# A change to a kernel

A Trainium2 kernel in Tile. Each change is traced through the code before it is run; then its result is given, and at the end why.

## The inputs

From the reference program:

~~~python
D_MODEL = 1024
BATCH = 1
SEQ = 4096
DEPTH = 1
D_MIX = D_MODEL
D_ATTN = D_MIX // 2
D_POOL = D_MIX - D_ATTN
HEAD_DIM = 64
N_Q_HEADS = D_ATTN // HEAD_DIM
N_KV_HEADS = 2
Q_PER_KV = N_Q_HEADS // N_KV_HEADS
D_KV = N_KV_HEADS * HEAD_DIM
WINDOW = 128
BLOCK = 128
N_BUCKETS = 32
MAX_DISTANCE = 128
POOL_WINDOWS = (2, 4, 8, 16)
N_POOL_GROUPS = len(POOL_WINDOWS)
POOL_GROUP = D_POOL // N_POOL_GROUPS
D_IN = 2 * D_ATTN + 2 * D_KV + 2 * D_POOL
EPS = 1e-6
NEG = -1e30
kernel_name = "hymba_bidir_swa_pool_hybrid"
_drawn_inputs = setup_inputs
def setup_inputs(seed: int = 0) -> dict:
    key = jax.random.key(seed)
    ks = jax.random.split(key, 10)
    f32 = jnp.float32
    x = jax.random.normal(ks[0], (BATCH, SEQ, D_MODEL), f32)
    pre_norm_g = 1.0 + 0.05 * jax.random.normal(ks[1], (DEPTH, D_MODEL), f32)
    w_in = jax.random.normal(ks[2], (DEPTH, D_MODEL, D_IN), f32) * D_MODEL ** -0.5
    rel_bias = 0.5 * jax.random.normal(ks[3], (N_BUCKETS, N_Q_HEADS), f32)
    attn_sink = 0.5 * jax.random.normal(ks[4], (DEPTH, N_Q_HEADS), f32)
    pool_w = jax.random.normal(ks[5], (DEPTH, N_POOL_GROUPS, POOL_GROUP, POOL_GROUP), f32) * POOL_GROUP ** -0.5
    pool_scale = 1.0 + 0.1 * jax.random.normal(ks[6], (DEPTH, D_POOL), f32)
    w_out = jax.random.normal(ks[7], (DEPTH, D_MIX, D_MODEL), f32) * D_MIX ** -0.5
    post_norm_g = 1.0 + 0.05 * jax.random.normal(ks[8], (DEPTH, D_MODEL), f32)
    return {"x": x, "pre_norm_g": pre_norm_g, "w_in": w_in, "rel_bias": rel_bias,
            "attn_sink": attn_sink, "pool_w": pool_w, "pool_scale": pool_scale,
            "w_out": w_out, "post_norm_g": post_norm_g}
def setup_inputs(seed=0):
    import zlib
    import numpy as np
    out = dict(_drawn_inputs(seed))
    spreads = {}
    factors = {'attn_sink': 8.0}
    for name, (base, spread) in spreads.items():
        noise = np.random.default_rng([zlib.crc32(name.encode()), seed]).standard_normal(out[name].shape)
        drawn = base * np.exp(spread * noise) if base else spread * noise
        out[name] = __import__('jax').numpy.asarray(drawn.astype(out[name].dtype))
    for name, factor in factors.items():
        out[name] = (out[name] * factor).astype(out[name].dtype)
    return out
~~~

## The kernel

This version passes the check below. Parts that the changes do not touch are left out, as marked.

~~~python
from contextlib import ExitStack
import numpy as np
import concourse.bass as bass
import concourse.tile as tile
from concourse import mybir
from concourse._compat import with_exitstack
F32 = mybir.dt.float32
F16 = mybir.dt.float16
BF16 = mybir.dt.bfloat16
I32 = mybir.dt.int32
AF = mybir.ActivationFunctionType
ALU = mybir.AluOpType
PSUM = bass.MemoryType.PSUM
DRAM = bass.MemoryType.DRAM
P = 128
S = 4096
D = 1024
KT = D // P
T = 512
NM = S // T
NB = S // P
# ... lines 22 to 27 stand in the diff
W_BUFS = 6
EPS = 1e-6
NEG = -1e30
NF = 4 * P
FR = 32
A_GP, A_GA, A_U = 0, 4, 8
B_K, B_V, B_Q = 0, 1, 2
SB = 12
O11, O12, O21, O22, OT1, OT2, OT4, OT3 = range(8)
HK = KT // 2
UT = 2 * P
NU = S // UT
H_SCALE = 2.0**9
HALF = 2 * P
X_SQ = 1.0 / (D**0.5 * H_SCALE)
W_SCALE = 2.0**14
QKV_EVAC = 2.0**-13
UP_EVAC = 2.0**-35
GA_SCALE = 2.0**-35
P_SCALE = 2.0**14
@with_exitstack
def hybrid_layer(ctx: ExitStack, tc, io, out):
    nc = tc.nc
    ctx.enter_context(nc.allow_low_precision("float16 pairs that carry a float32"))
    const = ctx.enter_context(tc.tile_pool(name="const", bufs=1))
    comm = ctx.enter_context(tc.tile_pool(name="comm", bufs=2))
    dram = ctx.enter_context(tc.tile_pool(name="dram", bufs=1, space=DRAM))
    gemm = ctx.enter_context(tc.tile_pool(name="gemm", bufs=1, space=PSUM))
    banks = [0]
    def bank(name):
        banks[0] += 1
        return gemm.tile([P, T], F32, name=name, tag=f"acc{banks[0] % 3}")
    g_pre = const.tile([P, KT], F32, name="g_pre")
    nc.sync.dma_start(g_pre, io["g_pre"])
# ... lines 62 to 65 left out
    xt = const.tile([P, 3, 2, 2, HK, HALF], F16, name="xt")
    raw16 = raw.rearrange("p s d -> p (s d)").bitcast(F16)
# ... lines 68 to 78 left out
    cga = const.tile([P, 2], F32, name="cga")
# ... lines 80 to 88 left out
    x_scr = dram.tile([NU, P, 2, 2, HK, HALF], F16, name="x_scr")
# ... lines 90 to 92 left out
    w_scr = dram.tile([8, P, 2, HK, 512], F16, name="w_scr")
    wb_scr = dram.tile([2, P, 2, D], F16, name="wb_scr")
    wq_scr = dram.tile([8, P, 2, 2, 512], F16, name="wq_scr")
    y_scr = dram.tile([NM, 2, P, 2, 2, HK, HALF], F16, name="y_scr")
    def scale_pow(dst, n2, floor, top, op=ALU.add):
# ... lines 98 to 117 left out
    with ExitStack() as actx:
        pa = actx.enter_context(tc.tile_pool(name="pa", bufs=2))
        pa1 = actx.enter_context(tc.tile_pool(name="pa1", bufs=1))
        psa = actx.enter_context(tc.tile_pool(name="psa", bufs=2, space=PSUM))
# ... lines 122 to 125 left out
        wa = pa1.tile([P, 3, 2, 7 * HK, HALF], F16, name="wa")
# ... lines 127 to 131 left out
        raw_free, c_free = list(range(W_BUFS)), list(range(8))
        def c_get():
            return c_free.pop(0)
# ... lines 135 to 137 left out
        def due(t, fn, *args):
            plan.append((t, len(plan), fn, args))
# ... lines 140 to 144 left out
        def x_square(b, eng=None, src=None):
            junk = pa.tile([P, D], BF16, name=f"jk{b}", tag="sq")
            m, i = divmod(b, BPM)
            if i == 0:
                rs_t[m] = pa.tile([P, 2, BPM], F32, name=f"ssq{m}", tag="ssq")
            acc = rs_t[m][:, 0, i : i + 1]
            src = ybig[:, b] if src is None else src
            if eng is None:
                nc.scalar.activation(junk, src, AF.Square, scale=X_SQ, accum_out=acc)
            else:
                eng.tensor_tensor_reduce(
                    out=junk, in0=src, in1=src, scale=X_SQ**2, scalar=0.0,
                    op0=ALU.mult, op1=ALU.add, accum_out=acc,
                )
        def x_scale(m, i, n=1):
            s, r = rs_t[m][:, 0, i : i + n], rs_t[m][:, 1, i : i + n]
            nc.gpsimd.tensor_scalar(
                out=s, in0=s, scalar1=D * EPS * X_SQ**2, scalar2=None, op0=ALU.add
# ... lines 163 to 166 left out
        def x_pair(b):
            return (
                cbig[:, 2 * b : 2 * b + 2].rearrange("p a d -> p (a d)").bitcast(F16)
# ... lines 170 to 182 left out
        def x_turn(b):
            h, i = divmod(b, 2)
# ... lines 185 to 195 left out
        PLACE = {
# ... lines 197 to 202 left out
        def x_nat_square(b):
            x_square(b, None, xn_t.pop(b))
        def rs_row(m):
            nc.sync.dma_start(rs_scr[m].rearrange("(b p) -> p b", p=P), rs_t[m][:, 1])
        def rs_spread(m):
            rb_t[m] = pa1.tile([P, T], F32, name=f"rb{m}", tag="rb")
# ... lines 209 to 213 left out
        def y_load(m, i):
            h, s = divmod(i, 2)
# ... lines 216 to 235 left out
        def x_sum(name, eng=nc.vector):
            o, a, b, op = {
                "S1": (Y22, Y21, Y22, ALU.add), "S3": (Y21, Y11, Y21, ALU.subtract),
# ... lines 239 to 250 left out
        gb = g_pre.rearrange("p (k o) -> p k o", o=1).to_broadcast([P, KT, P])
        def raw_get(key):
            w_t[key] = raw_free.pop(0)
# ... lines 254 to 262 left out
        def raw_put(key):
            if w_t[key] >= W_BUFS:
                i = 2 * (w_t.pop(key) - W_BUFS)
                c_free.extend((i, i + 1))
                return
            raw_free.append(w_t.pop(key))
            if raw_wait:
                raw_load(*raw_wait.pop(0))
# ... lines 271 to 284 left out
        def w_fold_act(si, part):
            for k in range(4 * part, 4 * part + 4):
# ... lines 287 to 291 left out
        def u_prod(j, half):
            wt = raw_of(("u", j))
            pp = psa.tile([P, 4, P], F32, name=f"wup{j}_{half}", tag="wup", bufs=3)
# ... lines 295 to 300 left out
        def u_fold(j, half):
            if half == 0:
                w_t[A_U + j] = w_t.pop(("u", j))
            ks = slice(half * 4, half * 4 + 4)
            nc.vector.tensor_tensor(
                out=raw_k(A_U + j)[:, ks, :], in0=w_t.pop(("up", j, half)), in1=gb[:, ks, :],
                op=ALU.mult,
            )
        def w_square_raw(si):
            t = pa.tile([P, 2, T], F32, name=f"sq{si}", tag="gp", bufs=3)
# ... lines 311 to 314 left out
        def w_norm_raw(si, of):
# ... lines 316 to 318 left out
            sq = sq_t.pop(si)
            for k in range(KT):
                nc.tensor.matmul(
                    n2_t[of][:, 0 if first else 1], gg[:, k, :], sq[:, k, :],
                    start=(k == 0 and first), stop=(k == KT - 1), skip_group_check=True,
# ... lines 324 to 334 left out
        def w_scale(si):
            scale_pow(sc[:, si : si + 1], n2_t.pop(si), 1e-20, W_SCALE)
        def pair_scale(s1):
            n2 = n2_t.pop(s1)
# ... lines 339 to 359 left out
        def gate_scale():
            nc.vector.tensor_reduce(
                out=cga[:, 0:1], in_=sc[:, A_GA : A_GA + 4], axis=mybir.AxisListType.X, op=ALU.min
            )
            nc.vector.reciprocal(cga[:, 1:2], cga[:, 0:1])
            nc.vector.tensor_scalar(
                out=cga[:, 0:1], in0=cga[:, 0:1], scalar1=GA_SCALE, scalar2=None, op0=ALU.mult
            )
        def w_place(si, a):
            g, r = divmod(si, 4)
            n, c = divmod(r, 2)
# ... lines 371 to 379 left out
        def t_sums(s1, eng=nc.vector):
# ... lines 381 to 391 left out
        def t_place(s1, i, a):
            g, c = divmod(s1, 4)
# ... lines 394 to 411 left out
        def wb_high(j):
            s = raw_get(("wb", j)).bitcast(F16).rearrange("p (a d) -> p a d", a=2)
# ... lines 414 to 422 left out
        def wb_store(j):
            nc.sync.dma_start(wb_scr[j], w_t.pop(("wbs", j)))
            raw_put(("wb", j))
        def wb_load():
            assert sorted(raw_free) == list(range(W_BUFS))
# ... lines 428 to 438 left out
        def q_get(key):
            s = raw_get(key).bitcast(F16).rearrange("p (a d) -> p a d", a=2)
# ... lines 441 to 455 left out
        def q_store(c, g):
            s = w_t.pop(("qo", c, g, "o"))
            for i, slot in enumerate(((0, 1), (2, 3), (7, 6), (5, 4))[g]):
# ... lines 459 to 473 left out
        def row_prod():
            row_t["p"] = psa.tile([NH, 512], F32, name="fp", tag="wup", bufs=3)
# ... lines 476 to 528 left out
        def bias_head(h):
            nc.vector.scalar_tensor_tensor(
                out=bias[:, h, :], in0=bias[:, h, :], scalar=invc[:, h : h + 1], in1=row_t["m"],
                op0=ALU.mult, op1=ALU.add,
            )
        out_t = {}
        def out_scales():
            nc.vector.tensor_tensor(
                out=rowsc[:, 0:4], in0=cga[:, 1:2].to_broadcast([P, 4]),
# ... lines 538 to 561 left out
        def out_sigma():
            scale_pow(sigma, n2_t.pop("out"), 1e-36, W_SCALE)
# ... lines 564 to 594 left out
        def wo_pair(o):
            return raw_of(("p", o)).bitcast(F16).rearrange("p (a d) -> p a d", a=2)
# ... lines 597 to 618 left out
        def u_tile(m, n):
            if (m, n) not in u_t:
                u_t[m, n] = pa.tile([P, 2, T + 16], F32, name=f"u{m}_{n}", tag="u", bufs=3)
            return u_t[m, n]
        def g_tile(m, n):
            if (m, n) not in g_t:
                g_t[m, n] = pa.tile([P, 2, T], F32, name=f"gp{m}_{n}", tag="gp", bufs=3)
            return g_t[m, n]
        def ga_tile(*key):
            if key not in s_t:
                s_t[key] = pa.tile(
                    [P, T], F32, name="sga" + "_".join(map(str, key)), tag="ga", bufs=2
                )
            return s_t[key]
        def plain_dest(si):
            if si >= A_GA:
                return ga_tile(0, si)
            n, c = divmod(si, 2)
            return g_tile(0, n)[:, c]
        def silu(si):
            nc.scalar.activation(
                plain_dest(si), acc_t.pop((0, si)), AF.Silu, scale=cg[:, si : si + 1]
            )
        def ga_store0(j):
            s = s_t.pop((0, A_GA + j))
# ... lines 644 to 647 left out
        def u_keep0(j):
            n, c = divmod(j, 2)
            nc.scalar.copy(u_tile(0, n)[:, c, 8 : 8 + T], acc_t.pop((0, A_U + j)))
# ... lines 651 to 660 left out
        def pool_tile(m, j):
            w = 2 << j
            n, c = divmod(j, 2)
            u = u_t[m, n][:, c]
            cur, n = u, T + 16
            for lv in range(j + 1):
                n -= 1 << lv
                nxt = pa.tile([P, T + 16], F32, name=f"ws{m}_{j}_{lv}", tag="ws")
                nc.vector.tensor_tensor(
                    out=nxt[:, :n], in0=cur[:, :n], in1=cur[:, (1 << lv) : (1 << lv) + n],
                    op=ALU.add,
# ... lines 672 to 683 left out
            if m == NM - 1 and j > 1:
                t = pa.tile([P, D], F32, name=f"yt{m}_{j}", tag="xn")[:, :T]
            else:
                t = pa.tile([P, T], F32, name=f"yt{m}_{j}", tag="yt")
# ... lines 688 to 692 left out
        def pool_gate(m, j):
            n, c = divmod(j, 2)
# ... lines 695 to 699 left out
        def pool_store(m, j):
            nc.sync.dma_start(
                yp_scr[m * BPM : (m + 1) * BPM, :, j].rearrange("b p t -> p b t"),
                yt_t.pop((m, j)).rearrange("p (b t) -> p b t", b=BPM),
# ... lines 704 to 713 left out
        def warm_up():
            junk = psa.tile([P, 512], F32, name="warm", tag="wup", bufs=3)
            for n in range(6):
                nc.tensor.matmul(junk, ones16, gg[:, :4], start=(n == 0), stop=(n == 5))
        def weight(si, a, k, slot=None):
            g, r = divmod(si, 4)
            n, c = divmod(r, 2)
            s, kk = divmod(k, HK)
            return wa[:, g, a, (2 * n + s) * HK + kk, c * P : (c + 1) * P]
        def mm_block(si, i):
            if i == 0:
                acc_t[0, si] = bank(f"gp0_{si}")
            h, b = divmod(i, 2)
            n = 0
            for terms in (((0, 0), (0, 1)), ((1, 0),)):
                for k in range(KT):
                    for wi, xi in terms:
                        nc.tensor.matmul(
# ... lines 732 to 734 left out
                            skip_group_check=True,
                        )
                        n += 1
        def mm(si):
            acc = acc_t[0, si] = bank(f"a0_{si}")
            a3, n = acc.rearrange("p (h t) -> p h t", h=2), 0
# ... lines 741 to 762 left out
        QU, QP, QG = 2, 0, 1
# ... lines 764 to 768 left out
        def product(m, op, q):
            name, slot, what = STEPS[op]
            if what == "p1":
                acc_t[m, q, "a"] = gemm.tile([P, 2, HALF], F32, name=f"ch{m}_{q}", tag=f"acc{q}")
            elif what == "c11":
                acc_t[m, q, "b"] = psa.tile(
                    [P, 2, HALF], F32, name=f"pb{m}_{q}", tag="wup", bufs=3
                )
            elif what == "c22":
                acc_t[m, q, "a"] = gemm.tile([P, 2, HALF], F32, name=f"cl{m}_{q}", tag=f"acc{q}")
            acc = acc_t[m, q, "b" if what == "c11" else "a"]
            fresh = what in ("p1", "c11", "c22")
            cp, w, _ = PLACE[name]
            x = couple(m, cp)[:, w]
            n = 0
            for k in range(HK):
                for wi, xi in ((0, 0), (1, 0), (0, 1)):
                    for c in range(2):
                        nc.tensor.matmul(
                            acc[:, c], wa[:, q, wi, slot * HK + k, c * P : (c + 1) * P], x[:, xi, k, :],
                            start=(fresh and n == 0), stop=(n > 3 * 2 * HK - 3),
                            skip_group_check=True,
                        )
                        n += 1
        def flat(acc):
            return acc.rearrange("p c t -> p (c t)")
# ... lines 795 to 797 left out
        def dest(m, q, n, h):
            hs = slice(HALF * h, HALF * h + HALF)
            if q == QU:
                return u_tile(m, n)[:, :, 8 + HALF * h : 8 + HALF * h + HALF]
            if q == QP:
                return g_tile(m, n)[:, :, hs]
            return ga_tile(m, n, h).rearrange("p (c t) -> p c t", c=2)
        def join(m, q, b, part, n, h):
            c = cbig[:, c_t[m, q, part]].rearrange("p (c t) -> p c t", c=2)
            nc.vector.tensor_tensor(
                out=dest(m, q, n, h) if q == QU else c, in0=acc_t[m, q, b], in1=c, op=ALU.add
            )
            if q == QU:
                c_free.append(c_t.pop((m, q, part)))
# ... lines 812 to 817 left out
        def gates(m, q, part, n, h):
            silus(m, q, n, h, cbig[:, c_t[m, q, part]].rearrange("p (c t) -> p c t", c=2))
            c_free.append(c_t.pop((m, q, part)))
# ... lines 821 to 825 left out
        def plain_ga(m, n, h):
            ga_bank[n, h] = acc = (
                psa.tile([P, 2, HALF], F32, name=f"pg{n}{h}", tag="wup", bufs=3) if n
                else gemm.tile([P, 2, HALF], F32, name=f"pg{n}{h}", tag=f"acc{QG}")
            )
            i = 0
            for w in range(2):
                x = couple(m, "XW"[h])[:, w]
                for k in range(HK):
                    for wi, xi in ((0, 0), (1, 0), (0, 1)):
                        for c in range(2):
                            nc.tensor.matmul(
                                acc[:, c],
                                wa[:, QG, wi, (2 * n + w) * HK + k, c * P : (c + 1) * P],
                                x[:, xi, k, :], start=(i == 0), stop=(i > 3 * 2 * KT - 3),
                                skip_group_check=True,
# ... lines 842 to 845 left out
        def ga_store(m, n, h):
            s = s_t.pop((m, n, h))
# ... lines 848 to 853 left out
        def after(m, op, q, t):
# ... lines 855 to 864 left out
            else:
                part = {"c11": "p1", "c22": "u4", "c21": "u2"}[what]
                due(t, join, m, q, "b" if what == "c11" else "a", part, n, h)
                if q != QU:
                    due(t + 0.8, gates, m, q, part, n, h)
# ... lines 870 to 893 left out
        for b, (s, c, h, l) in enumerate(
# ... lines 895 to 931 left out
        def pair_split(s1, t):
# ... lines 933 to 935 left out
            for i, si in enumerate((s1, s1 + 2)):
# ... lines 937 to 963 left out
        for half in range(2):
# ... lines 965 to 969 left out
        for half in range(2):
# ... lines 971 to 1013 left out
        def x_loads(m, *ts):
            for i, (a, b) in enumerate(ts):
# ... lines 1016 to 1030 left out
        for i, name in enumerate(("S1", "S3", "S2", "S4")):
# ... lines 1032 to 1044 left out
        def macro_x(m, t, op, s21, s4, s3, ys):
# ... lines 1046 to 1056 left out
            for y, d in zip((0, 3, 1, 2), ys):
# ... lines 1058 to 1065 left out
            for i, name in enumerate(("S1", "S3", "S2", "S4")):
# ... lines 1067 to 1099 left out
        def q_pair(c, m, d, sums, *parts):
# ... lines 1101 to 1103 left out
            for t, si, part in ((3.4, s1, 0), (6.0, s1, 1), (8.6, s2, 0), (11.2, s2, 1)):
                at_(m, d + t, w_fold_act, si, part)
# ... lines 1106 to 1111 left out
            for g, (mm, h) in enumerate(parts):
# ... lines 1113 to 1122 left out
        for k, (m, a, b) in enumerate((
# ... lines 1124 to 1144 left out
        for m in range(1, NM):
# ... lines 1146 to 1165 left out
            for i in range(7):
                for c, q in enumerate(quads):
# ... lines 1168 to 1170 left out
        with tc.manual_schedule(engines={E.PE, E.DVE, E.Activation, E.Pool, E.SP}):
            for t, n, fn, args in sorted(plan, key=lambda s: s[:2]):
                fn(*args)
    pb = ctx.enter_context(tc.tile_pool(name="pb", bufs=2, reuse_waits="tile"))
    pb1 = ctx.enter_context(tc.tile_pool(name="pb1", bufs=1, reuse_waits="tile"))
    ps_s = ctx.enter_context(tc.tile_pool(name="ps_s", bufs=1, space=PSUM, reuse_waits="tile"))
    ps_o = ctx.enter_context(tc.tile_pool(name="ps_o", bufs=1, space=PSUM, reuse_waits="tile"))
    wo = {
        o: pb1.tile([P, 2, HK, 512], F16, name=f"wo{o}")
# ... lines 1180 to 1183 left out
    k_all = pb1.tile([P, 2, RK], F16, name="k_all")
    wq_b = pb1.tile([P, 3, 2, 2, HK, P], F16, name="wq_b")
    p_all = pb1.tile([P, 4, 3 * P], F32, name="p_all")
    q_t, v_t = {}, {}
    def rb(b):
        return NB - 1 - b
    def ru(u):
        return NU - 1 - u
# ... lines 1192 to 1195 left out
    def x_half(u):
        m, h = divmod(ru(u), 2)
# ... lines 1198 to 1211 left out
    def split_h(dst_h, acc):
        nc.scalar.mul(dst_h, acc, QKV_EVAC)
    def split_l(dst_h, dst_l, acc):
        nc.vector.scalar_tensor_tensor(
            out=dst_l, in0=acc, scalar=QKV_EVAC, in1=dst_h, op0=ALU.mult, op1=ALU.subtract
        )
    def project_t(acc, j, x):
        n = 0
        for k in range(KT):
            for w, a in ((0, 0), (1, 0), (0, 1)):
                nc.tensor.matmul(
                    acc, wkv[:, w, j, k, :], x[:, k // HK, a, k % HK, :], start=(n == 0),
# ... lines 1224 to 1226 left out
    pt, p_t, s_t, nm_t, den_t, rd_t, pn_t = {}, {}, {}, {}, {}, {}, {}
    def keys(b):
        return [kb for kb in range(3) if 0 <= rb(b) - 1 + kb < NB]
    plan = []
    def due(t, fn, *args):
        plan.append((t, len(plan), fn, args))
    s_bank = [ps_s.tile([P, 2, 512], F32, name=f"s{i}") for i in range(2)]
    def scores(b, half):
        u, tl = b // 2, rb(b) % 2 * P
        kbs = keys(b)
        first = (rb(b) - 1 + kbs[0]) * P
        if 0 < b < NB - 2:
            parts = [(QR * r, QR, QR * r, QR * r + NK) for r in range(P // QR)]
        else:
            parts = [(0, P, 0, len(kbs) * P)]
        s_t[b, half] = s_bank
        for jj in range(2):
            for n, (qi, ki) in enumerate(((0, 0), (1, 0), (0, 1))):
                for r0, nr, lo, hi in parts:
                    k0 = (first + lo) % RK
                    cut = min(hi, lo + RK - k0)
                    for c0, c1, kc in ((lo, cut, k0), (cut, hi, 0)):
                        for gg in range(2 * (c1 > c0)):
                            a = slice(64 * gg, 64 * gg + 64)
                            nc.tensor.matmul(
                                s_bank[jj][r0 : r0 + nr, gg, c0:c1],
                                q_t[u, half][a, qi, jj, tl + r0 : tl + r0 + nr],
                                k_all[a, ki, kc : kc + c1 - c0], start=(n == 0 and c0 == lo),
                                stop=(n == 2 and c1 == hi), skip_group_check=True,
                            )
    def logits(b, half, i):
        kbs = keys(b)
        nk, lo, j0 = len(kbs) * P, kbs[0] * P, 2 * half
        if i == 0:
            nm_t[b, half] = pb.tile([P, 4], F32, name=f"nm{b}_{half}", tag="nm")
            den_t[b, half] = pb.tile([P, 4], F32, name=f"den{b}_{half}", tag="den")
            rd_t[b, half] = pb.tile([P, 2, 4], F32, name=f"rd{b}_{half}", tag="rd")
            p_t[b, half] = p_all
        jj, gg = divmod(i, 2)
        hh, h = 2 * gg + jj, 4 * gg + j0 + jj
        nc.vector.tensor_tensor_reduce(
            out=p_t[b, half][:, hh, :nk], in0=s_t[b, half][jj][:, gg, :nk],
            in1=bias[:, h, lo : lo + nk], scale=negc[:, h : h + 1], scalar=nsink[:, h : h + 1],
            op0=ALU.add, op1=ALU.min, accum_out=nm_t[b, half][:, hh : hh + 1],
        )
    def exps(b, half, i):
        nk = len(keys(b)) * P
        jj, gg = divmod(i, 2)
# ... lines 1275 to 1280 left out
    def sinks(b, half):
        nc.vector.tensor_tensor(
            out=rd_t[b, half][:, 1].rearrange("p (g j) -> p g j", g=2),
            in0=nm_t[b, half].rearrange("p (g j) -> p g j", g=2),
            in1=nsink.rearrange("p (g j) -> p g j", g=2)[:, :, 2 * half : 2 * half + 2],
            op=ALU.subtract,
        )
    def sink_exps(b, half):
        es = rd_t[b, half][:, 1]
        nc.scalar.activation(es, es, AF.Exp)
    def denominators(b, half):
        den, rd = den_t.pop((b, half)), rd_t[b, half]
        nc.vector.tensor_tensor(out=den, in0=den, in1=rd[:, 1], op=ALU.add)
        nc.vector.reciprocal(rd[:, 0], den)
        nc.vector.tensor_scalar(
            out=rd[:, 0], in0=rd[:, 0], scalar1=P_SCALE, scalar2=None, op0=ALU.mult
        )
    def prob_view(b, half):
        nk = len(keys(b)) * P
        return pn_t[b, half][:, : 8 * nk].rearrange("p (v h k) -> p v h k", v=2, h=4)
    def probs(b, half, i):
        nk = len(keys(b)) * P
        if i == 0:
            pn_t[b, half] = pb.tile(
                [P, 2 * 4 * 3 * P], F16, name=f"pn{b}_{half}", tag="pn", bufs=PN_BUFS
            )
        nc.scalar.activation(
            prob_view(b, half)[:, 0, i], p_t[b, half][:, i, :nk], AF.Copy,
            scale=rd_t[b, half][:, 0, i : i + 1],
        )
    def rests(b, half, i):
        nk = len(keys(b)) * P
        pn4 = prob_view(b, half)
        nc.vector.scalar_tensor_tensor(
# ... lines 1315 to 1324 stand in the diff
    def softmax(b, half, t):
        starts.append(t)
        due(t + 2.8, sinks, b, half)
        due(t + 3.25, sink_exps, b, half)
        for i in range(4):
            due(t + 0.1 + 0.67 * i, logits, b, half, i)
            due(t + 0.8 + 0.8 * i, exps, b, half, i)
            due(t + 4.5 + 0.6 * i, probs, b, half, i)
            due(t + 5.1 + 0.62 * i, rests, b, half, i)
        due(t + 4.3, denominators, b, half)
        due(t + 7.8, turn, b, half)
    def clear(t, room):
        for s in starts:
            if s + 7.8 - room < t < s + 7.85:
                return s + 7.85
        return t
    def settled(entries):
        on_dve = (gate, sum1, sum2, gain11, add, q_join, q_join3, mean, rest_v, rest_q)
        on_act = (begin, square, high, rescale, q_keep, keep_v, keep_q, keep_kq)
        others = (low, sum3, sum4, gain, rest_kq, add_x, store_sum)
        last, taken, done = {}, {}, []
        for t, n, fn, args in sorted(entries, key=lambda s: s[:2]):
            if fn in on_dve + on_act + others:
                spans = ()
                if fn is gain11:
                    spans = ((0.05, 4.45, 4.45, 1),)
                elif fn in on_dve:
                    spans = ((0.05, 4.2, 2.85, 2), (0.05, 4.45, 4.45, 1), (0.05, 7.0, 7.0, 99))
                elif fn is rescale:
                    spans = ((-0.6, 6.4, 6.4, 99),)
                elif fn is store_sum:
                    spans = ()
                elif fn in on_act:
                    spans = ((0.75, 3.5, 3.3, 1), (0.75, 6.4, 6.4, 99))
                elif fn is rest_kq and args[-1] is nc.vector:
# ... lines 1360 to 1362 left out
                for i, s in enumerate(starts):
                    for j, (a, b, c, most) in enumerate(spans):
# ... lines 1365 to 1369 left out
                if fn is gate:
# ... lines 1371 to 1373 left out
                elif fn is rest_kq and args[-1] is nc.vector:
# ... lines 1375 to 1381 left out
                if fn in (mean, rescale, add_x, store_sum):
                    key = ("end",) + args
                    if fn is mean:
# ... lines 1385 to 1387 left out
                    if fn is store_sum:
# ... lines 1389 to 1395 left out
            elif fn in (load_x, load_ga, pool_in):
                t = clear(t, 4.0 if fn is load_x else 1.0)
# ... lines 1398 to 1400 left out
    def proj_k(u, i):
        kv_t[u] = gemm.tile([P, 2, UT], F32, name=f"kv{u}", tag=f"acc{i}")
# ... lines 1403 to 1416 left out
    def k_part(u, i):
        ts = slice(ru(u) * UT % RK, ru(u) * UT % RK + UT)
# ... lines 1419 to 1425 left out
    def keep_v(u):
        v_t[u] = pb.tile([P, 2, 2, P], F16, name=f"vv{u}", tag="v", bufs=3)
        split_h(v_t[u][:, 0], v_acc(u))
    def rest_v(u):
        split_l(v_t[u][:, 0], v_t[u][:, 1], v_acc(u))
        kv_t.pop(u)
    def q_acc(key, bank):
        kv_t[key] = gemm.tile([P, 2, UT], F32, name="aq" + "_".join(map(str, key)), tag=f"acc{bank}")
        return kv_t[key]
    def q_terms(acc, x, slot, first, last):
        w, n = wq(slot), 0
        for k in range(HK):
            for wi, xi in ((0, 0), (1, 0), (0, 1)):
                for jj in range(2):
                    nc.tensor.matmul(
                        acc[:, jj], w[:, wi, jj, k, :], x[:, xi, k, :],
                        start=(first and n == 0), stop=(last and n > 3 * 2 * HK - 3),
                        skip_group_check=True,
                    )
                    n += 1
    def proj_q(u, half, i):
        acc, x = q_acc((u, half), i), x_half(u)
        for s in range(2):
            q_terms(acc, x[:, s], 2 * half + s, s == 0, s == 1)
    def q_tile(u, half):
        q_t[u, half] = pb.tile([P, 2, 2, UT], F16, name=f"q{u}_{half}", tag=f"q{half}", bufs=1)
# ... lines 1452 to 1454 left out
    def rest_q(u, half, key):
        q = q_t[u, half]
        split_l(q[:, 0], q[:, 1], kv_t.pop(key))
    def keep_kq(u, half, m, i):
        nc.scalar.copy(q_tile(u, half)[:, 0], kq[m, i])
    def rest_kq(u, half, m, i, eng=nc.gpsimd):
        q = q_t[u, half]
        eng.tensor_tensor(out=q[:, 1], in0=kq.pop((m, i)), in1=q[:, 0], op=ALU.subtract)
    Q_STEPS = {
        "p1": ("X", 0, 0), "p2": ("X", 1, 1), "p6": ("Y", 0, 4), "p5": ("Y", 1, 2),
        "p3": ("Z", 0, 3), "p7": ("Z", 1, 5), "p4": ("W", 1, 6),
    }
    kq = {}
    def q_product(m, what, bank, onto=None):
        name, i, slot = Q_STEPS[what]
        acc = q_acc((m, what), bank) if onto is None else kv_t[m, onto]
        q_terms(acc, x_slot(m, name)[:, i], slot, onto is None, True)
    def q_keep(m):
        kq[m, 1] = pb.tile([P, 2, UT], F32, name=f"kq1_{m}", tag="kq1", bufs=1)
        nc.scalar.mul(kq[m, 1], kv_t[m, "p1"], QKV_EVAC)
    def q_join(m, what, i, o):
        if o == 2 and what == "p5":
            kq[m, 2] = pb.tile([P, 2, UT], F32, name=f"kq2_{m}", tag="kq2", bufs=1)
        nc.vector.scalar_tensor_tensor(
            out=kq[m, o], in0=kv_t[m, what], scalar=QKV_EVAC, in1=kq[m, i], op0=ALU.mult,
            op1=ALU.add,
        )
    def q_join3(m):
        acc = kv_t[m, "p3"]
        nc.vector.scalar_tensor_tensor(
            out=acc, in0=kq[m, 2], scalar=1.0 / QKV_EVAC, in1=acc, op0=ALU.mult, op1=ALU.add
        )
    ga_t, o_t = {}, {}
# ... lines 1488 to 1494 stand in the diff
        for half in range(2):
            n = 0
            for i, kb in enumerate(kbs):
                ku, kt = divmod(rb(b) - 1 + kb, 2)
                v = v_t[ru(ku)]
                for vi, pi in ((0, 0), (1, 0), (0, 1)):
                    for g in range(2):
                        a = slice(64 * g, 64 * g + 64)
                        nc.tensor.matmul(
                            o_ps[a, 2 * half : 2 * half + 2], v[:, vi, kt, a],
# ... lines 1505 to 1516 stand in the diff
    def spare32(tile, i):
        return spare16(tile, 2 * D * i, 2 * D).bitcast(F32)
    def high(u, name, f):
        if u:
            tag = {"12": "s1"}.get(name, name)
            y = pb.tile([P, 4, 2, P], F16, name=f"y{name}_{u}", tag=f"y{tag}", bufs=1)
        else:
            n = 1024 * ("22", "12", "11", "21").index(name)
            y = spare16(wb_l, 2048 + n, 1024).rearrange("p (k v t) -> p k v t", k=4, v=2)
        y_t[u, name] = y
        nc.scalar.copy(y[:, :, 0], f(u))
    def low(u, name, f, eng=nc.gpsimd):
        y = y_t[u, name]
        eng.tensor_tensor(out=y[:, :, 1], in0=f(u), in1=y[:, :, 0], op=ALU.subtract)
    def pair(t, u, name, f):
        due(t, high, u, name, f)
        due(t + 0.65, low, u, name, f)
    def a11(u):
        return at[2 * u + 1]
    def a21(u):
        return at[2 * u]
    def a12(u):
        return yf[u, 1]
    def a22(u):
        return yf[u, 0]
    def a_s1(u):
        return yf[u, 2]
    def pool_in(u, i):
        yf[u, i] = pb.tile([P, 4, P], F32, name=f"yf{i}_{u}", tag=f"yf{i}", bufs=1)
        nc.sync.dma_start(yf[u, i], yp_scr[rb(2 * u + i)])
    def sum1(u):
        yf[u, 2] = pb.tile([P, 4, P], F32, name=f"s1_{u}", tag="s1", bufs=1)
        nc.vector.tensor_tensor(out=yf[u, 2], in0=a21(u), in1=a22(u), op=ALU.add)
# ... lines 1550 to 1564 left out
    LO, HI = slice(0, 512), slice(512, D)
    last_z = {}
    def last_product(i, name, o, c, first):
        if first:
            n = {(1, 0): 0, (1, 1): 2, (0, 0): 1}.get((i, c))
            last_z[i, c] = (
                gemm.tile([P, 512], F32, name=f"z{i}{c}", tag=f"acc{n}") if n is not None
# ... lines 1572 to 1575 left out
        for k in range(HK):
            for yi, wi in ((0, 0), (0, 1), (1, 0)):
                nc.tensor.matmul(
                    last_z[i, c], y[:, k, yi, :], wo[o][:, wi, k, :],
                    start=(first and n == 0), stop=(not first and n == 3 * HK - 1),
                    skip_group_check=True,
# ... lines 1582 to 1588 left out
    def last_square(i, c):
        junk = pb.tile([P, 512], BF16, name=f"jkz{i}{c}", tag="junk", bufs=1)
# ... lines 1591 to 1594 left out
    def product(u, name, o, tag, acc=None):
        y = y_t.pop((u, name))
        if acc is None:
            z_t[u, tag] = gemm.tile([P, 512], F32, name=f"m{name}_{u}", tag=f"acc{tag}")
        n = 0
        for k in range(HK):
            for yi, wi in ((0, 0), (0, 1), (1, 0)):
                nc.tensor.matmul(
                    z_t[u, tag], y[:, k, yi, :], wo[o][:, wi, k, :],
                    start=(n == 0 and acc is None), stop=(n == 3 * HK - 1),
                    skip_group_check=True,
                )
                n += 1
    def open_unit(u):
        if u > 1:
            mo_t[u] = [pb.tile([P, D], F32, name=f"mo{u}_0", tag="mo0", bufs=2)]
# ... lines 1611 to 1614 left out
        ss_t[u] = pb.tile([P, 4], F32, name=f"ss{u}", tag="ss")
    def begin(u, bank=0):
        open_unit(u)
        nc.scalar.copy(mo_t[u][0][:, HI], z_t[u, bank])
    def open_second(u):
        mo_t[u].append(pb.tile([P, D], F32, name=f"mo{u}_1", tag="mo1", bufs=1))
    def square(u, i, c, bank=None):
        junk = pb.tile([P, 512], BF16, name=f"jkb{u}_{i}{c}", tag="junk", bufs=1)
        src = mo_t[u][i][:, (LO, HI)[c]] if bank is None else z_t[u, bank]
# ... lines 1624 to 1626 left out
    def gain11(u, bank=0):
        nc.vector.tensor_tensor(
            out=mo_t[u][0][:, LO], in0=z_t[u, bank], in1=gpost[:, LO], op=ALU.mult
# ... lines 1630 to 1633 left out
    def add(u, dst, src, bank):
        (i, c), (k, e) = dst, src
        mo = mo_t[u]
        nc.vector.tensor_tensor(out=mo[i][:, c], in0=z_t[u, bank], in1=mo[k][:, e], op=ALU.add)
    def load_xr(u, i):
        b = 2 * u + 1 - i
        xr_t[b] = spare32(wb_h, b - 1) if b else spare32(wb_l, 0)
        nc.sync.dma_start(xr_t[b], io["x"][rb(b) * P : (rb(b) + 1) * P, :])
    def mean(u, i):
        ss = ss_t[u]
        ms = pb.tile([P, 1], F32, name=f"ms{u}_{i}", tag="ms")
        nc.vector.tensor_scalar(
            out=ms, in0=ss[:, 2 * i : 2 * i + 1], scalar1=ss[:, 2 * i + 1 : 2 * i + 2],
            scalar2=epss, op0=ALU.add, op1=ALU.add,
        )
        rs_t[u, i] = pb.tile([P, 1], F32, name=f"rs{u}_{i}", tag="rs")
        nc.gpsimd.tensor_tensor(out=rs_t[u, i], in0=ms, in1=mhalf, op=ALU.pow)
    def residual(u, i, cs):
        xr = xr_t[2 * u + 1 - i][:, cs]
        nc.vector.scalar_tensor_tensor(
            out=xr, in0=mo_t[u][i][:, cs], scalar=rs_t[u, i], in1=xr, op0=ALU.mult, op1=ALU.add
        )
    def rescale(u, i):
        mo = mo_t[u][i]
        nc.scalar.activation(mo, mo, AF.Copy, scale=rs_t[u, i])
    def add_x(u, i):
        b = rb(2 * u + 1 - i)
        nc.gpsimd.dma_start(mo_t[u][i], io["x"][b * P : (b + 1) * P, :], accum_op=ALU.add)
    def store_sum(u, i):
        b = rb(2 * u + 1 - i)
        nc.sync.dma_start(out[b * P : (b + 1) * P, :], mo_t[u][i])
    def store(u, i, cs):
        b = 2 * u + 1 - i
        nc.sync.dma_start(out[rb(b) * P : (rb(b) + 1) * P, cs], xr_t[b][:, cs])
    def load_wo(o):
        nc.sync.dma_start(wo[o], w_scr[o])
    now = [0.0]
    dummy = pb1.tile([P, 1], F32, name="dummy")
    def pe(us, fn, *args):
        due(now[0], fn, *args)
        now[0] += us
        return now[0]
    free = [0.0, 0.0]
    def visit(b, half):
        now[0] = max(now[0], free[0])
        t = max(pe(1.1, scores, b, half), free[1])
        softmax(b, half, t)
        free[:] = t + 2.9, t + 7.9
    def do_kv(u, i=2, late=0.0, k_high=0.0, k_low=0.5):
        pe(2.6, proj_k, u, i)
        t = pe(2.8, proj_v, u)
        due(t - 2.8 + late + k_high, keep_k, u)
        due(t - 2.8 + late + k_low, rest_k, u)
        due(t + late, keep_v, u)
        due(t + 0.5 + late, rest_v, u)
    def do_q(u, half, i):
# ... lines 1690 to 1697 stand in the diff
        else:
            if b == NB - 2:
                sums(b // 2, t + 6.0, 4.0)
            else:
                sums(b // 2, t + 3.9)
    M = 2.6
    def mix_p1(u, f):
        due(pe(M, product, u, "11", O11, f), begin, u, f)
    def mix_p4(u, f):
        pe(M, product, u, "22", OT4, f)
    def mix_p2(u, f):
        t = pe(M, product, u, "12", O21, f, True)
        due(t, square, u, 0, 0, f)
        due(t + 0.1, gain11, u, f)
    def mix_p6(u, f):
        due(pe(M, product, u, "s2", OT2, f), add, u, (0, HI), (0, HI), f)
    def mix_p7(u, f, f4):
        t = pe(M, product, u, "s3", OT3, f)
        due(t - 0.1, open_second, u)
        due(t, add, u, (1, HI), (0, HI), f)
        due(t + 0.1, add, u, (1, LO), (1, HI), f4)
        due(t + 1.4, square, u, 1, 0)
        due(t + 2.0, gain, u, 1, LO)
    def mix_p5(u, f):
        t = pe(M, product, u, "s1", OT1, f)
        due(t, add, u, (1, HI), (1, HI), f)
        due(t + 0.7, square, u, 1, 1)
        due(t + 1.4, gain, u, 1, HI)
        finish(u, 1, t + 4.0)
    def mix_p3(u, f):
        t = pe(M, product, u, "s4", O22, f, True)
        due(t, add, u, (0, HI), (0, HI), f)
        due(t + 0.7, square, u, 0, 1)
# ... lines 1731 to 1749 left out
    for n, o in enumerate((O11, O21, OT2, OT4)):
        due((4.0, 9.0, 32.0, 40.0)[n], load_wo, o)
    for slot in (4, 5, 6):
        due(18.0 + slot, load_wq, slot, slot)
    do_q(u, 0, 2)
    due(now[0] - 2.0, lambda: nc.scalar.activation(dummy, mhalf, AF.Exp))
    do_kv(u, 0, 0.0, 0.2, 0.8)
    visit(NB - 1, 0)
    do_q(u, 1, 1)
    due(pe(2.6, q_product, 1, "p1", 0), q_keep, 1)
    due(now[0], load_x, 1, "Y")
    visit(NB - 1, 1)
    do_kv(u - 1, 2, 0.0, 0.7, 1.9)
    visit(NB - 2, 0)
    turn_22(u, now[0] + 5.0)
    turn_12(u, now[0] + 5.7)
    do_q(u - 1, 0, 1)
    now[0] += 0.9
    attend(NB - 1)
    due(now[0] + 1.0, load_ga, NB - 2)
    visit(NB - 2, 1)
    do_q(u - 1, 1, 1)
    due(now[0], load_wq, 7, 2)
    due(now[0] + 0.1, load_x, 1, "Z")
    do_kv(u - 2, 2)
    for m in range(1, NM):
        ua, ub = NU - 2 * m, NU - 1 - 2 * m
        visit(2 * ua + 1, 0)
        if m > 1:
            mix_p5(ua + 2, 0)
            turn_12(ua + 1, now[0] + 0.1)
            mix_p1(ua + 1, 1)
            mix_p3(ua + 2, 0)
        else:
# ... lines 1784 to 1790 stand in the diff
        if m > 1:
            due(now[0], load_x, m, "Z")
            due(pe(M, q_product, m, "p1", 0), q_keep, m)
            due(pe(M, q_product, m, "p6", 2), q_join, m, "p6", 1, 1)
        visit(2 * ua, 0)
        quads_in(ua, now[0] + 9.0 * (m == 1))
        if m == 1:
            due(now[0], load_wo, OT1)
            due(now[0] + 4.0, load_wo, O22)
        t = pe(M, q_product, m, "p2", 0, "p1")
        due(t, keep_q, ub, 0, (m, "p1"))
        due(t + 0.6, rest_q, ub, 0, (m, "p1"))
        def rest_of_12():
            t = pe(M, q_product, m, "p3", 1)
            due(t, q_join3, m)
            due(t + 0.7, keep_q, ub, 1, (m, "p3"))
            due(t + 1.3, rest_q, ub, 1, (m, "p3"))
        if m > 1:
            mix_p6(ua + 1, 1)
# ... lines 1810 to 1816 stand in the diff
        rest_of_12()
        mix_p4(ua + 1, 0)
        turn_22(ua, now[0])
        mix_p7(ua + 1, 2, 0)
        visit(2 * ub + 1, 0)
        mix_p5(ua + 1, 1)
# ... lines 1823 to 1829 stand in the diff
        do_kv(ub - 1, 2, 0.0, 0.7, 1.9)
        mix_p2(ua, 0)
        visit(2 * ub, 0)
        quads_in(ub, now[0])
        t = pe(M, q_product, m, "p7", 1)
        due(t, q_join, m, "p7", 2, 2)
# ... lines 1836 to 1842 stand in the diff
        due(now[0], keep_kq, ub - 1, 1, m, 2)
        due(now[0] + 0.6, rest_kq, ub - 1, 1, m, 2, kq_eng)
        t = pe(M, q_product, m, "p4", 1, "p7")
        due(t, q_join, m, "p7", 1, 1)
        due(t + 0.7, keep_kq, ub - 1, 0, m, 1)
        due(t + 1.3, rest_kq, ub - 1, 0, m, 1, kq_eng)
        if m + 1 < NM:
            do_kv(ub - 2, 0, 0.0, 1.2, 1.9)
            turn_22(ub, now[0])
            mix_p7(ua, 1, 2)
    plan[:] = settled(plan)
    z = now[0]
    V, G = nc.vector, nc.gpsimd
    def at_(t, fn, *args):
        due(z + t, fn, *args)
    def soft(b, half, tl, te, td, tp, tr, tt):
        at_(tl + 2.5, sinks, b, half)
        at_(te + 2.6, sink_exps, b, half)
        for i in range(4):
            at_(tl + 0.62 * i, logits, b, half, i)
            at_(te + 0.65 * i, exps, b, half, i)
            at_(tp + 0.55 * i, probs, b, half, i)
            at_(tr + 0.62 * i, rests, b, half, i)
        at_(td, denominators, b, half)
        at_(tt, turn, b, half)
    def cast(th, tw, u, name, f, eng):
        at_(th, high, u, name, f)
        at_(tw, low, u, name, f, eng)
    def ending(u, i, tm, tr, split=False):
        at_(tm, mean, u, i)
        if u > 1:
            at_(tr, rescale, u, i)
            at_(tr + 1.2, add_x, u, i)
            at_(tr + 5.5, store_sum, u, i)
            return
        for n, cs in enumerate((LO, HI) if split else (slice(0, D),)):
# ... lines 1879 to 1886 left out
    at_(11.5, values, 2)
# ... lines 1888 to 1895 left out
    at_(29.5, values, 1)
# ... lines 1897 to 1901 left out
    at_(44.6, values, 0)
# ... lines 1903 to 1910 left out
    at_(2.7, add, 2, (1, HI), (0, HI), 0)
    at_(3.4, add, 2, (1, LO), (1, HI), 2)
    at_(5.3, add, 2, (1, HI), (1, HI), 1)
    at_(12.9, square, 2, 1, 0)
    at_(13.6, square, 2, 1, 1)
    at_(13.4, add, 2, (0, HI), (0, HI), 1)
# ... lines 1917 to 1935 left out
    at_(25.3, add, 1, (0, HI), (0, HI), 1)
    cast(26.05, 26.3, 1, "s4", a12, G)
    at_(26.1, add, 1, (1, HI), (0, HI), 0)
    at_(26.8, add, 1, (1, LO), (1, HI), 2)
    at_(29.7, square, 1, 1, 0)
    at_(29.7, add, 1, (1, HI), (1, HI), 1)
    at_(33.7, square, 1, 1, 1)
    at_(34.2, add, 1, (0, HI), (0, HI), 1)
# ... lines 1944 to 1971 left out
    with tc.manual_schedule(engines={E.PE, E.DVE, E.Activation, E.Pool, E.SP}):
        for t, n, fn, args in sorted(plan, key=lambda s: s[:2]):
# ... lines 1974 to 1985 left out
def _edge_table():
    t = np.concatenate([np.arange(8), np.arange(S - 8, S)])
    rows = []
    for w in (2, 4, 8, 16):
        left, right = w // 2, w - 1 - w // 2
        rows.append(w / (np.minimum(t + right + 1, S) - np.maximum(t - left, 0)))
    return np.asarray(rows, np.float32)
# ... lines 1993 to 2031 left out
~~~

## The check

Each version is built for the chip and then run in the instruction-level simulator with its race detector on. The run must end, and the outputs must be finite and agree with the reference within bounds. A version can fail by a data race, a semaphore race, a deadlock, NaN or inf, wrong values, a read of memory that it has not written, or a refusal by the build. The simulator fills memory that was never written with NaN and refuses most reads of bytes that still belong to an earlier tile. Tile gives a tile its slot at its first write; tiles of one tag take their slots in the order in which the code first writes them, while other ready work may be reordered; a deadlock over slots is found when the kernel is built.

## Change 1, to the kernel above

~~~diff
--- before.py
+++ after.py
@@ -22,6 +22,7 @@
 BPM = T // P
 NH = 8
 PT_BUFS = 3
+QH = 64
 PN_BUFS = 2
 QR = 32
 NK = 2 * P + QR
@@ -1315,10 +1316,12 @@
             out=pn4[:, 1, i], in0=p_t[b, half][:, i, :nk], scalar=rd_t[b, half][:, 0, i : i + 1],
             in1=pn4[:, 0, i], op0=ALU.mult, op1=ALU.subtract,
         )
+    pt_all = pb1.tile([P, PT_BUFS, 2 * 4 * 3, P], F16, name="pt_all")
+    pt_free, slot_t = list(range(PT_BUFS)), {}
     def turn(b, half):
         kbs = keys(b)
-        t = pb.tile([P, 2 * 4 * 3, P], F16, name=f"pt{b}_{half}", tag="pt", bufs=PT_BUFS)
-        t4 = t[:, : 8 * len(kbs), :]
+        slot_t[b, half] = pt_free.pop(0)
+        t4 = pt_all[:, slot_t[b, half], : 8 * len(kbs), :]
         nc.sync.dma_start(t4, pn_t[b, half][:, : 8 * len(kbs) * P], transpose=True)
         pt[b, half] = t4.rearrange("p (v g j k) q -> p v g j k q", v=2, g=2, j=2)
     starts = []
@@ -1488,7 +1491,41 @@
     def load_ga(b):
         ga_t[b] = pb.tile([P, 4, P], F32, name=f"gb{b}", tag="gb", bufs=1)
         nc.sync.dma_start(ga_t[b], ga_scr[rb(b)])
-    def values(b):
+    def values_cut(b, bank):
+        o_ps = ps_o.tile([P, 4, P], F32, name=f"o{b}", tag="o")
+        p_ps = gemm.tile([P, 512], F32, name=f"ob{b}", tag=f"acc{bank}")
+        o_lo = o_ps.rearrange("p h q -> p (h q)")[:, : 4 * QH].rearrange("p (h q) -> p h q", q=QH)
+        o_hi = p_ps[:, : 4 * QH].rearrange("p (h q) -> p h q", q=QH)
+        s0, s1 = sorted(s01 := [slot_t[b, half] for half in range(2)])
+        o_t[b] = o_lo, o_hi, s01 != [s0, s1]
+        p = pt_all[:, s0 : s1 + 1 : s1 - s0].rearrange(
+            "p s (v g j k) q -> p v g s j k q", v=2, g=2, j=2
+        )
+        terms = ((0, 0), (1, 0), (0, 1))
+        lo, hi, whole = slice(0, QH), slice(QH, P), slice(0, P)
+        groups = (
+            [(0, n, kb, whole) for n in range(3) for kb in (0, 1)]
+            + [(1, n, kb, whole) for n in range(3) for kb in (1, 2)],
+            [c for n in range(3) for c in ((0, n, 2, lo), (1, n, 0, hi))],
+        )
+        begun = set()
+        for part, cuts in enumerate(groups):
+            for m, (side, n, kb, rows) in enumerate(cuts):
+                ku, kt = divmod(rb(b) - 1 + kb, 2)
+                vi, pi = terms[n]
+                for g in range(2):
+                    a = slice(64 * g, 64 * g + 64)
+                    nc.tensor.matmul(
+                        (o_lo, o_hi)[side][a], v_t[ru(ku)][rows, vi, kt, a],
+                        p[rows, pi, g, :, :, kb, (lo, hi)[side]],
+                        start=(side, g) not in begun, stop=(part == 1 and m >= len(cuts) - 2),
+                        skip_group_check=True,
+                    )
+                    begun.add((side, g))
+    def values(b, bank=None):
+        pt_free.extend(slot_t[b, half] for half in range(2))
+        if bank is not None:
+            return values_cut(b, bank)
         kbs = keys(b)
         o_ps = o_t[b] = ps_o.tile([P, 4, P], F32, name=f"o{b}", tag="o")
         last = 3 * len(kbs) - 1
@@ -1505,12 +1542,25 @@
                             pt[b, half][:, pi, g, :, i, :], start=(n == 0), stop=(n == last),
                         )
                     n += 1
+    def gated(b, o, hi, ho, qs):
+        nc.vector.scalar_tensor_tensor(
+            out=at[b][:, ho, qs], in0=o[:, hi], scalar=cga[:, 0:1], in1=ga_t[b][:, ho, qs],
+            op0=ALU.mult, op1=ALU.mult,
+        )
+    def gate_side(b, side):
+        if side:
+            at[b] = pb.tile([P, 4, P], F32, name=f"at{b}", tag="at")
+        qs = (slice(0, QH), slice(QH, P))[side]
+        hs = [slice(0, 4)], [slice(0, 4)]
+        if o_t[b][2]:
+            hs = [slice(0, 2), slice(2, 4)], [slice(2, 4), slice(0, 2)]
+        for hi, ho in zip(*hs):
+            gated(b, o_t[b][side], hi, ho, qs)
     def gate(b):
+        if isinstance(o_t[b], tuple):
+            return gate_side(b, 0)
         at[b] = pb.tile([P, 4, P], F32, name=f"at{b}", tag="at")
-        nc.vector.scalar_tensor_tensor(
-            out=at[b], in0=o_t.pop(b), scalar=cga[:, 0:1], in1=ga_t.pop(b), op0=ALU.mult,
-            op1=ALU.mult,
-        )
+        gated(b, o_t[b], slice(0, 4), slice(0, 4), slice(0, P))
     at, yf, y_t, mo_t, z_t, ss_t, xr_t, rs_t = {}, {}, {}, {}, {}, {}, {}, {}
     def spare16(tile, start, n):
         return tile.rearrange("p a k c -> p (a k c)")[:, start : start + n]
@@ -1690,8 +1740,10 @@
         t = pe(5.3, proj_q, u, half, i)
         due(t, keep_q, u, half, (u, half))
         due(t + 0.6, rest_q, u, half, (u, half))
-    def attend(b):
-        t = pe(2.1, values, b)
+    def attend(b, bank=None):
+        t = pe(2.1 if bank is None else 1.8, values, b, bank)
+        if bank is not None:
+            due(t, gate_side, b, 1)
         due(t, gate, b)
         if b % 2:
             pair(t + 0.8, b // 2, "11", a11)
@@ -1784,7 +1836,7 @@
             due(now[0], load_wo, OT3)
             mix_p1(ua + 1, 1)
             due(pe(M, q_product, m, "p6", 2), q_join, m, "p6", 1, 1)
-        attend(2 * ua + 2)
+        attend(2 * ua + 2, 2 if m > 1 else None)
         due(now[0] + 2.0, load_ga, 2 * ua + 1)
         visit(2 * ua + 1, 1)
         mix_p2(ua + 1, 1)
@@ -1810,7 +1862,7 @@
         due(pe(M, q_product, m, "p5", 2), q_join, m, "p5", 1, 2)
         if m == 1:
             mix_p6(ua + 1, 0)
-        attend(2 * ua + 1)
+        attend(2 * ua + 1, 0 if m > 1 else None)
         due(now[0] + 2.0, load_ga, 2 * ua)
         visit(2 * ua, 1)
         due(now[0] + 5.0, load_x, m, "W")
@@ -1823,7 +1875,7 @@
         turn_12(ua, now[0] + 0.1)
         mix_p1(ua, 0)
         mix_p3(ua + 1, 1)
-        attend(2 * ua)
+        attend(2 * ua, 0)
         due(now[0] + 2.0, load_ga, 2 * ub + 1)
         visit(2 * ub + 1, 1)
         due(now[0] + 4.5, load_x, m + 1, "X")
@@ -1836,7 +1888,7 @@
         due(t + 2.0, load_x, m + 1, "Y")
         mix_p6(ua, 0)
         mix_p4(ua, 2)
-        attend(2 * ub + 1)
+        attend(2 * ub + 1, 0)
         due(now[0] + 2.0, load_ga, 2 * ub)
         visit(2 * ub, 1)
         kq_eng = nc.vector if m + 1 == NM else nc.gpsimd
~~~

### Trace

1. Inventory, in diff order.
 - `QH = 64` is a new constant.
 - `pt_all` in `pb1` replaces three `pt` slots of `pb`. `pt_free`/`slot_t` hand out the slots by hand, and `turn` takes one.
 - `values_cut(b, bank)` is new. It writes an `o` tile in `ps_o` and a `gemm` tile with tag `acc{bank}`. `values` now returns slots to `pt_free`.
 - `gated`, `gate_side` and `gate` read `o_t[b]`, `ga_t[b]` and write `at[b]` in two query halves.
 - `attend` gains `bank` and schedules `gate_side(b, 1)`.
 - Four call sites: `attend(2*ua+2, 2 if m > 1)`, `attend(2*ua+1, 0 if m > 1)`, `attend(2*ua, 0)`, `attend(2*ub+1, 0)`.

2. Space for `pt_all`: 3 × 24 × 128 × 2 bytes = 18,432 bytes per partition, the same as the three removed slots of 6,144. PSUM keeps eight banks: three `acc`, four in `s_bank`, one `o`. No growth.

3. Can `pt_free.pop(0)` meet an empty list? By `values(b)` the slots held are (b,0), (b,1) and at most (b-1,0). Then `values(b)` returns two before (b-1,1), whose visit comes after that attend. The peak is at most three of three. Reuse stays ordered because Tile tracks the accesses to `pt_all`: the next transpose must wait for the matmuls that read those bytes.

4. Do the cut key ranges lose probability? An interior row q scores keys inside q..q+256 of 384 (`NK = 288` for 32 rows). For q < 64 the largest key is 319, so block 2 needs rows 0..63 only: `(0, n, 2, lo)`. For q ≥ 64 the smallest is 64, so block 0 needs rows 64..127: `(1, n, 0, hi)`. The other two blocks of each side are whole. The ranges match.

5. Head order: sorted slots, say halves in slots 2 and 0, give s0=0, s1=2, and the slice `0:3:2` picks both. Output heads are then 2,3,0,1; the flag `s01 != [s0, s1]` is true and `gate_side` maps 0:2→2:4 and 2:4→0:2. With slots 0 and 1 the flag is false and the single slice 0:4 applies. Correct.

6. Matmul operands: output `[64, 4, 64]` is 256 elements, moving `[rows, 2, 2, 64]` is 256 too. `warm_up` in the passing code already writes a `[P, 512]` output from `gg[:, :4]`, so equal counts with unlike dims are accepted. 256 fp32 fit one bank.

7. Accumulation: each (side, g) starts once through `begun`. The Trainium skill's PSUM page has a start clear a bank on the quadrants written; g=0 covers partitions 0–63 and g=1 covers 64–127, and the sides have separate banks. The four groups do not disturb each other. Low-row and high-row half matmuls also target different banks, which avoids the collision between row tiles.

8. `at[b]`: `gate_side(b, 1)` is queued before `gate` at the same t and allocates it. `settled` can move `gate` but its moving lines are left out. The attend ends roughly 9 µs after the previous softmax start and about 1.1 before the next, outside the printed DVE windows (up to 7.0), so the printed lines show no inversion.

9. First call site, m = 2 onwards, bank 2. Just before it come `mix_p5(ua+2, 0)`, `mix_p1(ua+1, 1)`, `mix_p3(ua+2, 0)`. Bank 1 holds an open sum, which `mix_p2(ua+1, 1)` extends after the attend; bank 2's last user is the previous trip's `mix_p4(ua, 2)`, read by the add in `mix_p7(ua, 1, 2)`. That add is queued well before. Bank 2 is free, and `q_product(m, "p6", 2)` comes after `gate_side` has been queued.

10. Second call site, bank 0. Its last user is `p1` with `p2` added onto it; `keep_q` and `rest_q` are queued at p2's end, and a 2.6 µs product in bank 1 and `p5` in bank 2 precede the attend. No later product adds to that tile, so bank 0 can be released.

11. Third call site, `attend(2 * ua, 0)`, without any condition on m. The lines around it are
 `mix_p5(ua + 1, 1)`, `mix_p1(ua, 0)`, `mix_p3(ua + 1, 1)`, `attend(2 * ua, 0)`, visit, `do_kv(ub - 1, 2, ...)`, `mix_p2(ua, 0)`.
 Is bank 0 free here? `mix_p1(ua, 0)` calls `product(u, "11", O11, 0)` with `acc=None`, which creates `z_t[ua, 0]` with tag `acc0`. `begin` copies it, but that is not its last use: `mix_p2(ua, 0)` calls `product(u, "12", O21, 0, True)`, which creates no tile and adds 12 matmuls to the same `z_t[ua, 0]` with `start` false. `square` and `gain11` read it after that.

12. So at m = 1 (ua = 14, b = 28) `values_cut(28, 0)` asks for a second `acc0` tile while `z_t[14, 0]` is still in use. `gemm` has `bufs=1`. The release of `z_t[14, 0]` depends on all its accessors, mix_p2's matmuls and `gain11` included. Those matmuls stand later in PE order than values_cut's first write to `p_ps`, and `manual_schedule` lists `E.PE` and emits by plan time, so that order is kept. values_cut's matmul waits for a release that needs a later matmul of the same in-order engine: a cycle. Can `settled` reorder it? Its lists hold neither `values` nor `product`, so nothing printed moves either one. Before the change, `values` wrote only the `o` tile, so acc0 could stay open across this attend.

13. Fourth call site, bank 0: `mix_p6(ua, 0)` was the last user, read by one `add` and not extended; `mix_p4` holds bank 2 and `p7` holds bank 1. Bank 0 is the right choice there. Only the third site contradicts its neighbours.

14. Weighing: slot arithmetic, key cut, head swap and row-tile banks all close. The third site's acc0 conflict is met in the first trip, m = 1, on every schedule that keeps the PE order. Since the slot request precedes the old tile's last write, neither stale data nor wrong values can arise first; the build should find the slot cycle. The forecast is a deadlock.

Verdict before the run: it deadlocks (chance of passing: 4 in 100).

### Result

The version deadlocked.

~~~text
DeadlockException: Deadlock detected!
Tile ob28_7360 (needed by I-7373, InstMatmult from kernel.py::1518) is waiting for a slot of tag 'acc0' of pool 'gemm' (bufs=1); all of that tag's slots are held by m11_14_7304.
Tile gb27_7485 (needed by I-7486, InstDMACopy from kernel.py::1493) is waiting for a slot of tag 'gb' of pool 'pb' (bufs=1); all of that tag's slots are held by gb28_7163.
If the tiles on a line above must be live at the same time, raise bufs= for their tag or give some of them another tag.
  line 2080, in kernel: with tile.TileContext(nc, schedule_with_timeline_sim=True) as tc:
~~~

## Trying a fix

Steps 11 and 12 found this fault: `ob28_7360` is the `p_ps` tile of `values_cut(28, 0)`, and `m11_14_7304`, from `mix_p1(14, 0)`, holds `acc0`. The line for `gb27_7485` follows from it: `gb28_7163` awaits the stuck gates. The third call site needs another bank: `acc2`.

~~~diff
--- before.py
+++ after.py
@@ -1876,5 +1876,5 @@
         mix_p1(ua, 0)
         mix_p3(ua + 1, 1)
-        attend(2 * ua, 0)
+        attend(2 * ua, 2)
         due(now[0] + 2.0, load_ga, 2 * ub + 1)
         visit(2 * ub + 1, 1)
~~~

Bank 2 was last taken by `mix_p7(ua + 1, 2, 0)`, whose single add precedes `visit(2 * ub + 1, 0)`; its next user, `do_kv(ub - 1, 2, ...)`, comes after the attend and waits only for `gate_side(b, 1)`. Bank 1 would instead wait for the add of the adjacent `mix_p3`. No space is added. The other three sites show no open sum. The main risk is a hidden fault in the cut matmuls or in the left-out gate handling of `settled`. Chance of passing: 84 in 100.

The patched version passed the check.

The run confirms that bank 2 breaks the slot cycle, though the patched version was not run on a chip. It tests the borrowed banks together, and it shows that the order `settled` gives passes the check, not what that order is. The fix takes the place of bank 2's last `add` from the planned times; `settled` may move an `add`, and the lines that move it are left out. The patch cures the fault and gives up nothing of the change. Bank 1 is another place on the printed lines, but its tile would wait for the `add` of the adjacent `mix_p3(ua + 1, 1)`.

## Why change 1 failed

The deciding rule is how Tile hands out slots, and the message bears it out. With `bufs=1` and the engine order fixed by `manual_schedule`, a tag's next tile may first be written only after the last planned use of the tile that holds it. Before the change, `values` wrote only the `o` tile of `ps_o`, so the sum opened by `mix_p1(ua, 0)` could stay open across the attend until `mix_p2(ua, 0)` extended it.

On a chip. The build stops while the instructions are being ordered, so no program exists and nothing reaches a chip.

The trace in hindsight. The forecast was right, and steps 11 and 12 decided it. Step 8 leans on left-out lines of `settled`, and its "roughly 9 µs" is an estimate from planned times. The trace did not foresee the `gb` line of the message, which follows from the same stall.

No second fault showed. The patched version keeps the slot arithmetic, the key cut, the head swap and the other three bank choices, so its pass settles those doubts for the check.

To carry over. When a change borrows a tag whose slots may all be held in the middle of a planned engine order, list for each call site which tiles hold that tag and which later instructions still write or read them. If every slot is held and, for each holder, one of those uses stands behind the new first write on the same in-order engine, or waits for work that does, the plan is a slot cycle. A use on another engine that depends on no such work only makes the new write wait.
